# A change to a kernel

A Trainium2 kernel in raw Bass. Each change is traced through the code before it is run; then its result is given, and at the end why.

## The inputs

From the reference program:

~~~python
D_MODEL = 1024
BATCH = 1
SEQ = 512
DEPTH = 2
RET_HEADS = 4
RET_DK = 128
RET_DV = 256
RET_CHUNK = 128
SWA_Q_HEADS = 16
SWA_KV_HEADS = 2
SWA_HEAD_DIM = 64
WINDOW = 128
SWA_BLOCK = 128
D_FF = 2816
ROPE_THETA = 10000.0
NORM_EPS = 1e-6
MAX_POS_OFFSET = 1024
N_MOD = 9
RET_QK_WIDTH = RET_HEADS * RET_DK
RET_V_WIDTH = RET_HEADS * RET_DV
SWA_Q_WIDTH = SWA_Q_HEADS * SWA_HEAD_DIM
SWA_KV_WIDTH = SWA_KV_HEADS * SWA_HEAD_DIM
IN_SPLITS = (RET_QK_WIDTH, RET_QK_WIDTH, RET_V_WIDTH, RET_V_WIDTH, SWA_Q_WIDTH, SWA_KV_WIDTH, SWA_KV_WIDTH, D_MODEL, D_MODEL)
IN_COLS = sum(IN_SPLITS)
kernel_name = 'hybrid_retention_swa_macaron_adaln'
_drawn_inputs = setup_inputs
def setup_inputs(seed: int = 0) -> dict:
    key = jax.random.key(seed)
    ks = jax.random.split(key, 20)
    f32 = jnp.float32
    def dense(k, shape, fan_in, mult=1.0):
        return jax.random.normal(k, shape, f32) * (mult * fan_in ** -0.5)
    def gains(k, shape):
        return 1.0 + 0.05 * jax.random.normal(k, shape, f32)
    x = jax.random.normal(ks[0], (BATCH, SEQ, D_MODEL), f32)
    c = jax.random.normal(ks[1], (BATCH, D_MODEL), f32)
    offset = jax.random.randint(ks[2], (BATCH, 1), 0, MAX_POS_OFFSET, dtype=jnp.int32)
    positions = (offset + jnp.arange(SEQ, dtype=jnp.int32)[None, :]).astype(jnp.int32)
    return {
        'x': x,
        'c': c,
        'positions': positions,
        'norm_ffn1': gains(ks[3], (DEPTH, D_MODEL)),
        'norm_mix': gains(ks[4], (DEPTH, D_MODEL)),
        'norm_ffn2': gains(ks[5], (DEPTH, D_MODEL)),
        'final_norm': gains(ks[6], (D_MODEL,)),
        'w_ada': dense(ks[7], (DEPTH, D_MODEL, N_MOD * D_MODEL), D_MODEL, 0.5),
        'b_ada': 0.02 * jax.random.normal(ks[8], (DEPTH, N_MOD * D_MODEL), f32),
        'ffn1_w_up': dense(ks[9], (DEPTH, D_MODEL, 2 * D_FF), D_MODEL),
        'ffn1_w_down': dense(ks[10], (DEPTH, D_FF, D_MODEL), D_FF),
        'ffn2_w_up': dense(ks[11], (DEPTH, D_MODEL, 2 * D_FF), D_MODEL),
        'ffn2_w_down': dense(ks[12], (DEPTH, D_FF, D_MODEL), D_FF),
        'w_in': dense(ks[13], (DEPTH, D_MODEL, IN_COLS), D_MODEL),
        'sinks': jax.random.normal(ks[14], (DEPTH, SWA_Q_HEADS), f32),
        'w_branch_ret': dense(ks[15], (DEPTH, RET_V_WIDTH, D_MODEL), RET_V_WIDTH),
        'w_branch_swa': dense(ks[16], (DEPTH, SWA_Q_WIDTH, D_MODEL), SWA_Q_WIDTH),
        'w_out': dense(ks[17], (DEPTH, D_MODEL, D_MODEL), D_MODEL),
    }
def setup_inputs(seed=0):
    import zlib
    import numpy as np
    out = dict(_drawn_inputs(seed))
    spreads = {}
    factors = {'norm_ffn1': 5.276, 'norm_mix': 3.673, 'norm_ffn2': 5.129, 'sinks': 38.052}
    for name, (base, spread) in spreads.items():
        noise = np.random.default_rng([zlib.crc32(name.encode()), seed]).standard_normal(out[name].shape)
        drawn = base * np.exp(spread * noise) if base else spread * noise
        out[name] = jnp.asarray(drawn.astype(out[name].dtype))
    for name, factor in factors.items():
        out[name] = (out[name] * factor).astype(out[name].dtype)
    return out
~~~

## The kernel

This version passes the check below. Parts that the changes do not touch are left out, as marked.

~~~python
import numpy as np
import concourse.bass as bass
from concourse import mybir
from contextlib import ExitStack, contextmanager
D, T, DEPTH, P = 1024, 512, 2, 128
FF = 2816
KT = D // P
TT = T // P
FT = FF // P
HALF = FT // 2
RH, DV = 4, 256
QH, HD = 16, 64
EPS = 1e-6
MOD_TILES = 9 * KT
RQ, RK, RG, SQ, SK, SV, GR, GS = 0, 4, 16, 24, 32, 33, 34, 42
RV_COL = 1024
UP_UNIT, DOWN_UNIT = KT * P, HALF * P
HALF_PAIRS = HALF + KT // 2
# ... lines 19 to 25 left out
OUT0 = GATE_R0 + KT
FFN2 = OUT0 + KT // 2
LAYER_PAIRS = FFN2 + FFN_PAIRS
# ... lines 29 to 35 stand in the diff
LAYER_SPLITS = 4 * KT
LAYER_ROPES = 1 + 4 * RH
LAYER_SIDES = 1 + 6 * RH
ADDED = KT - 2
H_IN_A = 2 * KT - HALF
# ... lines 41 to 47 stand in the diff
C2 = float(np.array(int(C2), np.uint32).view(np.float32))
C3 = float(np.float32(TWO_PI - C1 - C2))
ROUND = 12582912.0
MASKED = -1e30
K_ID, K_COL = 0, P
K_FOLD = K_COL + 8
K_DECAY = K_FOLD + P
K_MASK = K_DECAY + RH * T
K_ALL = K_MASK + 2 * T
# ... lines 57 to 60 left out
    for col, half in ((0, 64), (2, 32)):
# ... lines 62 to 73 left out
    for half in range(2):
# ... lines 75 to 79 left out
def decoder(nc, x, c, positions, norm_ffn1, norm_mix, norm_ffn2, final_norm, w_ada, b_ada,
            ffn1_w_up, ffn1_w_down, ffn2_w_up, ffn2_w_down, w_in, sinks, w_branch_ret,
            w_branch_swa, w_out, consts, out):
    F, R, I32 = mybir.dt.float32, mybir.dt.float32r, mybir.dt.int32
    ACT, ALU, AX = mybir.ActivationFunctionType, mybir.AluOpType, mybir.AxisListType
    ctx = ExitStack()
    with ctx:
        def sb(name, shape, dtype):
            return ctx.enter_context(nc.sbuf_tensor("sb_" + name, shape, dtype))
        def sem(name):
            return ctx.enter_context(nc.semaphore(name))
        XV = sb("x_or_values", [P, KT, T], F)
        Hhi, Hlo = sb("h_hi", [P, KT, T], R), sb("h_lo", [P, KT, T], R)
        Ahi, Alo = sb("a_hi", [P, 2 * KT, T], R), sb("a_lo", [P, 2 * KT, T], R)
        raw = [sb(f"raw{s}", [P, DOWN_UNIT], F) for s in range(2)]
        Whi = [sb(f"w_hi{s}", [P, DOWN_UNIT], R) for s in range(2)]
        Wlo = [sb(f"w_lo{s}", [P, DOWN_UNIT], R) for s in range(2)]
        K = sb("consts", [P, K_ALL], F)
        cos_r, sin_r = sb("cos_r", [P, T], F), sb("sin_r", [P, T], F)
        cos_s, sin_s = sb("cos_s", [P, T], F), sb("sin_s", [P, T], F)
        pos_i, pos_f = sb("pos_i", [P, T], I32), sb("pos_f", [P, T], F)
        vcols = sb("vector_cols", [P, 64 + 2 * MOD_TILES], F)
        c_act = sb("c_act", [P, KT], F)
        mod = sb("mod", [P, MOD_TILES], F)
        gain = sb("gain", [P, KT], F)
        half_gate = sb("half_gate", [P, KT], F)
        sink = sb("sinks", [P, DEPTH * QH], F)
        sm = sb("small", [P, 128], F)
        scratch = sb("scratch", [P, 12544], F)
        def view(at, n):
            return scratch[:, at:at + n]
        squares = view(0, 1024).rearrange("p (s t) -> p s t", s=2)
        square_sum = view(1024, T)
# ... lines 113 to 119 stand in the diff
        shift_acc = [view(10496 + P * n, P) for n in range(4)]
        rstd_row = view(3584, 512)
        side, work = view(6400, 512), view(6912, 512)
# ... lines 123 to 133 stand in the diff
        sv_cur = view(2432, 256).rearrange("p (t d) -> p t d", d=HD)
        v_cur = view(2688, 1024).rearrange("p (t e) -> p t e", e=DV)
        sq = view(3712, 1024).rearrange("p (s t) -> p s t", s=2)
# ... lines 137 to 142 left out
        ident, ones = K[:, K_ID:K_ID + P], K[:, K_COL + 4:K_COL + 5]
        fold_rows = K[:, K_FOLD:K_FOLD + P]
        rstd = sm[:, 0:16]
        rs_t, rs_v = sm[:, 16:32], sm[:, 32:48]
# ... lines 147 to 152 stand in the diff
        pO = ctx.enter_context(nc.psum_tensor("ps_o", [P, T], F))
        pS = ctx.enter_context(nc.psum_tensor("ps_small", [P, T], F))
# ... lines 155 to 168 stand in the diff
        cols_ps, cols_done, c_done = sem("cols_ps"), sem("cols_done"), sem("c_done")
        xt_ps, xt_done = sem("xt_ps"), sem("xt_done")
        pos_done, ang_done_r, ang_done_s, tables_done = sem("pos_done"), sem("ang_done_r"), sem("ang_done_s"), sem("tables_done")
        sq_ready, sq_used, ss_ready, rstd_ready, rb_ready = sem("sq_ready"), sem("sq_used"), sem("ss_ready"), sem("rstd_ready"), sem("rb_ready")
        gain_ready, gx_hi, gx_lo, h_used = sem("gain_ready"), sem("gx_hi"), sem("gx_lo"), sem("h_used")
        shift_read, shift_made, shift_ps, shift_cols, scaled = sem("shift_read"), sem("shift_made"), sem("shift_ps"), sem("shift_cols"), sem("scaled")
        row_ready = sem("row_ready")
        key_biased, sv_biased, sv_ps = sem("key_biased"), sem("sv_biased"), sem("sv_ps")
        t_ready, split_hi, split_lo = sem("t_ready"), sem("split_hi"), sem("split_lo")
        act_hi, act_lo = sem("act_hi"), sem("act_lo")
        x_out, x_back = sem("x_out"), sem("x_back")
        v_ps, v_mean, v_done = sem("v_ps"), sem("v_mean"), sem("v_done")
        sv_done, k_zero, k_done = sem("sv_done"), sem("k_zero"), sem("k_done")
        swapped, rope_done = sem("swapped"), sem("rope_done")
        key_in, head_in = sem("key_in"), sem("head_in")
        scores, max_ready, exp_ready, p_ready = sem("scores"), sem("max_ready"), sem("exp_ready"), sem("p_ready")
        pt_ps, pt_act, pt_dve, o_ps, o_hi, o_done = (sem(n) for n in ("pt_ps", "pt_act", "pt_dve", "o_ps", "o_hi", "o_done"))
# ... lines 186 to 192 stand in the diff
        in_v = w_in.rearrange("l (k p) (m c) -> l m p k c", p=P, c=P)
        rv_v = w_in.rearrange("l (j k p) n -> l j p k n", p=P, k=2)
        sq_v = {n: w.rearrange("l (k p) (m c) -> l m p k c", p=P, c=P)
                for n, w in (("ret", w_branch_ret), ("swa", w_branch_swa), ("out", w_out))}
        ada_v = w_ada.rearrange("l (s k p) (j c) -> l j s p k c", p=P, s=2, c=256)
# ... lines 198 to 215 left out
        def pair_no(l, off):
            return l * LAYER_PAIRS + off
# ... lines 218 to 226 left out
        MOD_COL = {"ffn1": 0, "mix": 3 * KT, "ffn2": 6 * KT}
# ... lines 228 to 237 left out
        def normalised(name, k):
            if name != "mix" and k < H_IN_A:
                return Ahi[:, HALF + k, :], Alo[:, HALF + k, :]
            return Hhi[:, k, :], Hlo[:, k, :]
# ... lines 242 to 253 left out
        def angles(eng, st, col, n, ang, tmp):
            def op(out, in0, *a):
                st.mark(eng.tensor_scalar(out, in0, *a))
                st.wait()
            op(ang, pos_f[:, :], K[:, K_COL + col:K_COL + col + 1], None, ALU.mult)
            op(n, ang, 1.0 / TWO_PI, ROUND, ALU.mult, ALU.add)
            op(n, n, ROUND, None, ALU.subtract)
            for part in (C1, C2, C3):
                op(tmp, n, part, None, ALU.mult)
                st.mark(eng.tensor_tensor(ang, ang, tmp, ALU.subtract))
                st.wait()
            return eng.tensor_scalar(ang, ang, float(np.float32(-3.1415925)), float(np.float32(3.1415925)), ALU.max, ALU.min)
        @block.sync
# ... lines 267 to 299 stand in the diff
                    for s in range(2):
                        load(b0 + HALF + j, s, down_v[f][l, half, 2 * j + s], HALF)
# ... lines 302 to 312 stand in the diff
                load(pair_no(l, KV_PAIR), 1, in_v[l, SV])
                for j in range(2 * V_PAIRS):
                    if j == 4:
                        sp.wait_ge(sq_ready, 3 * KT * l + 2 * KT)
                        sp.dma_start(x_spill, XV[:, :, :].rearrange("p k t -> p (k t)")).then_inc(x_out, 16)
                    at = RV_COL + T * (j // 4)
# ... lines 319 to 343 left out
            for n in range(TT):
                sp.wait_ge(o_first, n + 1)
                sp.wait_ge(o_last, n + 1)
                sp.dma_start(out[0].rearrange("(t p) d -> p t d", p=P)[:, n, :], out_tok[:, n, :]).then_inc(stored, 16)
            sp.wait_ge(stored, 16 * TT)
# ... lines 349 to 358 stand in the diff
                    pool.wait_ge(sq_used, ADDED * no + k - 1)
                pool.sem_inc(carrier["pool"], 1)
                pool.tensor_tensor(square_sum, square_sum, squares[:, k % 2, :], ALU.add).then_inc(sq_used, 1)
            def shift_products(l, name, b, p, ready, value, between=lambda: None):
                pool.wait_ge(ready, value)
                pool.sem_inc(carrier["pool"], 1)
                for s in range(2):
                    if s:
                        between()
                    no, acc = shift_no(l, name) + 2 * p + s, shift_acc[2 * p + s]
# ... lines 369 to 373 left out
                    pool.tensor_tensor(shift_tmp.rearrange("p (k c) -> p k c", c=P), raw[s][:, 0:UP_UNIT].rearrange("p (k c) -> p k c", c=P),
                                       shift, ALU.mult).then_inc(shift_read, 1)
                    pool.wait_ge(shift_read, no + 1)
                    pool.sem_inc(carrier["pool"], 1)
                    for n in (UP_UNIT // 2, UP_UNIT // 4):
                        st.mark(pool.tensor_tensor(shift_tmp[:, 0:n], shift_tmp[:, 0:n], shift_tmp[:, n:2 * n], ALU.add))
# ... lines 380 to 389 stand in the diff
                shift_products(l, "mix", pair_no(l, KV_PAIR), 0, mod_done, fold_no(l, MIX_FOLD) + 2,
                               lambda: add_squares(3 * l + 1, ADDED))
                pool.wait_ge(ss_ready, 3 * l + 2)
                pool.sem_inc(carrier["pool"], 1)
# ... lines 394 to 425 left out
                with pool.If(l < DEPTH - 1):
                    shift_products(l + 1, "ffn1", pair_no(l + 1, 0), 1, mod_done, fold_no(l, NEXT_FOLD) + 2)
# ... lines 428 to 435 stand in the diff
                act.activation(Whi[s][:, 0:n], raw[s][:, 0:n], ACT.Copy).then_inc(hi_ready, 1)
            def square(no, k, s, ready, value):
                act.wait_ge(ready, value)
                if not isinstance(no, int):
                    act.wait_ge(ss_ready, no)
                if not isinstance(k, int) or k >= 3:
# ... lines 442 to 447 stand in the diff
                    act.dma_start(ada_raw[s], ada_v[l, q, s]).then_inc(ada_in[s], 16)
            def load_next_layers_job(l, n):
# ... lines 450 to 456 left out
            def scaled_hi(no, k):
                act.wait_ge(gain_ready, no + 1)
                act.activation(Hhi[:, k, :], XV[:, k, :], ACT.Copy, scale=gain[:, bass.ds(k, 1)]).then_inc(gx_hi, 1)
# ... lines 460 to 501 left out
            def ffn(l, f):
                name, first = FFN[f]
                for half in range(2):
                    b0, g0 = pair_no(l, first + half * HALF_PAIRS), gated_no(l, first + half * HALF_PAIRS)
                    a0 = FT * (2 * l + f) + HALF * half
                    q0 = FIRST_JOBS + HALF_JOBS * half
                    def up(i, n_next, load=None):
                        b, g = b0 + i, g0 + i
                        act.wait_ge(unit_done, 2 * b + 3)
                        act.wait_ge(bank_free[1], g + 1)
                        act.activation(side, pA[0][:, :], ACT.Silu).then_inc(bank_free[0], 1)
                        split_weights(b + 1, 0, n_next)
                        if load:
                            load(l, i)
                        split_weights(b + 1, 1, n_next)
# ... lines 517 to 523 stand in the diff
                    else:
                        own = None if f else (lambda l, i: load_job(l, q0 + i))
# ... lines 526 to 555 left out
            def exps(no, w):
                act.wait_ge(max_ready, no + 1)
                act.activation(exp_sink[w], sink_d[w], ACT.Exp)
                for n in range(4):
                    p = probs[w][:, 256 * n:256 * (n + 1)]
                    last = act.activation(p, p, ACT.Exp, bias=neg_m[w][:, n:n + 1], scale=HD ** -0.5,
                                          accum_out=row_sum[w][:, n:n + 1])
                last.then_inc(exp_ready, 1)
            def probs_out(no):
                act.wait_ge(pt_ps, 2 * no + 1)
                act.activation(probs_t[:, 0:T], pM[:, 2, :], ACT.Copy).then_inc(pt_act, 1)
            def swa_out(no, tile):
                act.wait_ge(o_ps, no + 1)
                act.activation(Ahi[:, KT + tile, :], pO[:, :], ACT.Copy).then_inc(o_hi, 1)
# ... lines 570 to 588 stand in the diff
                def hi(*ks):
                    for k in ks:
# ... lines 591 to 709 left out
        def _(dve):
            st = Steps(dve, dve_step)
            dve.sem_inc(lo_ready, 2)
            for s in range(2):
                dve.sem_inc(bank_free[s], 1)
            for own in (rope_done, mod_done, o_done, act_lo, mg_lo):
# ... lines 716 to 726 stand in the diff
                dve.wait_ge(hi_ready, 2 * b + s + 1)
                if shifts is not None:
                    dve.wait_ge(shift_read, shifts + s + 1)
                dve.tensor_tensor(Wlo[s][:, 0:n], raw[s][:, 0:n], Whi[s][:, 0:n].bitcast(F), ALU.subtract).then_inc(lo_ready, 1)
            def ada_sum_job(l, q, slot):
                no = job_no(l, q)
                for k in range(KT):
                    s, col = k // 4, c_act[:, k:k + 1]
                    if k % 4 == 0:
                        dve.wait_ge(ada_in[s], 16 * (no + 1))
                    if k == 0:
                        ins = dve.tensor_scalar(ada_acc, ada_raw[0][:, 0, :], col, None, ALU.mult)
# ... lines 739 to 751 left out
            def ada_store(fold, q, n, bias):
                dve.wait_ge(ada_fold, fold + 1)
                for a in range(4):
                    rows = slice(32 * a, 32 * (a + 1))
# ... lines 756 to 766 stand in the diff
                for _ in range(3):
                    chain += [
                        lambda: dve.tensor_tensor(a, y, y, ALU.mult),
                        lambda: dve.scalar_tensor_tensor(a, a, -0.5, v, ALU.mult, ALU.mult),
                        lambda: dve.scalar_tensor_tensor(y, a, 1.5, y, ALU.add, ALU.mult),
                    ]
                if last_scale:
                    chain += [lambda: dve.tensor_scalar(y, y, last_scale, None, ALU.mult)]
                for op in chain[:-1]:
                    st.mark(op())
                    st.wait()
                chain[-1]().then_inc(rstd_ready, 1)
# ... lines 779 to 782 left out
            def scaled_lo(no, k):
                dve.wait_ge(gx_hi, KT * no + k + 1)
                dve.scalar_tensor_tensor(Hlo[:, k, :], XV[:, k, :], gain[:, bass.ds(k, 1)], Hhi[:, k, :].bitcast(F),
                                         ALU.mult, ALU.subtract).then_inc(gx_lo, 1)
# ... lines 787 to 800 left out
            def first_pairs(l, f):
# ... lines 802 to 808 left out
                def value(p):
# ... lines 810 to 815 left out
                def rest(p):
                    dve.wait_ge(act_hi, a0 + p + 1)
                    dve.tensor_tensor(Alo[:, p, :], work, Ahi[:, p, :].bitcast(F), ALU.subtract).then_inc(act_lo, 1)
                def tile(k):
                    norm_tile(l, name, k)
                def lo(k):
# ... lines 822 to 829 stand in the diff
                lo(0)
                split_weights(b0 + 1, 0, UP_UNIT, shift_no(l, name) + 2)
# ... lines 832 to 864 left out
            def ffn(l, f):
                name, first = FFN[f]
                for half in range(2):
# ... lines 868 to 870 left out
                    def up(i, n_next, jobs=None):
                        b, g = b0 + i, g0 + i
                        split_weights(b + 1, 0, n_next)
                        dve.wait_ge(unit_done, 2 * b + 4)
                        dve.wait_ge(bank_free[0], g + 2)
                        dve.wait_ge(act_lo, a0 + i + 1)
                        dve.tensor_tensor(work, side, pA[1][:, :], ALU.mult).then_inc(bank_free[1], 1)
                        split_weights(b + 1, 1, n_next)
                        dve.wait_ge(act_hi, a0 + i + 1)
                        dve.tensor_tensor(Alo[:, i, :], work, Ahi[:, i, :].bitcast(F), ALU.subtract).then_inc(act_lo, 1)
                        if jobs:
                            jobs(i)
                    def own_job(n):
                        n = HALF_JOBS * half + n
                        ada_sum_job(l, FIRST_JOBS + n, n)
                    def next_layers_job(n):
# ... lines 887 to 894 stand in the diff
                        up(HALF - 1, DOWN_UNIT, None if f else (lambda n: own_job(n - 1)))
                        if f == 0:
# ... lines 897 to 903 left out
                    else:
                        own = None if f else own_job
# ... lines 906 to 940 left out
            def rope(no, side_no, ps, cos, sin, outs, s=None):
                dve.wait_ge(swapped, side_no + 1)
                dve.wait_ge(rope_done, no + 1)
                first = dve.tensor_tensor(work, ps[:, :], cos[:, :], ALU.mult)
# ... lines 945 to 977 left out
            def probs_out(no):
                dve.wait_ge(pt_ps, 2 * no + 2)
                dve.tensor_copy(probs_t[:, T:2 * T], pM[:, 3, :]).then_inc(pt_dve, 1)
# ... lines 981 to 1017 stand in the diff
                def tile(k):
                    norm_tile(l, "mix", k)
                def lo(k):
# ... lines 1021 to 1188 left out
            dve.wait_ge(rstd_ready, 4 * DEPTH + 1)
            for n in range(TT):
                dve.wait_ge(y_first, n + 1)
                dve.tensor_scalar(out_tok[:, n, 0:T], pM[:, n, :], rstd[:, n:n + 1], None, ALU.mult).then_inc(o_first, 1)
        @block.tensor
# ... lines 1194 to 1200 stand in the diff
                                    ident[0:MOD_TILES, 0:MOD_TILES])
            last.then_inc(cols_ps, 1)
# ... lines 1203 to 1209 stand in the diff
            def sum_squares(no):
                for part, tile in enumerate((square_sum, squares[:, 1, :])):
                    if part == 0:
                        pe.wait_ge(sq_used, ADDED * (no + 1))
                    else:
                        pe.wait_ge(sq_ready, KT * no + KT)
                    for t in range(TT):
# ... lines 1217 to 1245 stand in the diff
                pe.matmul(bank, Whi[s][:, w], lo, start=False, stop=False)
                return pe.matmul(bank, Wlo[s][:, w], hi, start=False, stop=last)
            def h_tile(k):
# ... lines 1249 to 1251 left out
            def start_unit(b, g, s):
                pe.wait_ge(lo_ready, 2 * b + s + 3)
                pe.wait_ge(bank_free[s], g + 1)
            def unit(b, g, s, tiles, at=0, n=KT, waits={}, used=(), after={}):
                start_unit(b, g, s)
                for k in range(n):
                    if k in waits:
                        pe.wait_ge(*waits[k])
                    last = product(pA[s][:, :], s, k, *tiles(at + k), k == 0, k == n - 1)
                    if k in used:
                        last.then_inc(h_used, 1)
                    if k in after:
                        after[k]()
                last.then_inc(unit_done, 1)
# ... lines 1266 to 1280 left out
            def spread_rstd(no, bank, at):
                pe.wait_ge(rstd_ready, no + 1)
                for t in range(TT):
# ... lines 1284 to 1290 stand in the diff
                    b0, g0 = pair_no(l, first + half * HALF_PAIRS), gated_no(l, first + half * HALF_PAIRS)
                    a0 = FT * (2 * l + f) + HALF * half
# ... lines 1293 to 1303 stand in the diff
                        for s in range(2):
                            unit(b0 + i, g0 + i, s, tile)
                    def down(j, between=lambda: None):
# ... lines 1307 to 1512 left out
~~~

## The check

Each version is built for the chip and then run in the instruction-level simulator with its race detector on. The run must end, and the outputs must be finite and agree with the reference within bounds. A version can fail by a data race, a semaphore race, a deadlock, NaN or inf, wrong values, a read of memory that it has not written, or a refusal by the build. The simulator fills memory that was never written with NaN and refuses most reads of bytes that still belong to an earlier tile. The race detector takes semaphore waits and drains, with what follows from them, as order. Queue order serves between TensorE's matmuls and transposes, except in the row-tile case below; on another engine it does not order a compute instruction's write after an earlier compute instruction's read, whatever the distance. It also counts as data races, when nothing orders them, two engines on one PSUM bank and 32-partition quadrant, reads included; two matmuls from different row tiles of one tiling mode into one bank and quadrant; and two Pool instructions in which different Q7 cores both read or both write the same 16 partitions, the cores being counted from each operand's start partition. A wait on an engine's compute instruction covers its earlier compute instructions. Most reads of SBUF or PSUM bytes last written under another tensor's name are refused, padding included.

## Change 1, to the kernel above

~~~diff
--- before.py
+++ after.py
@@ -29,7 +29,7 @@
 UNGATED = V_PAIRS
 LAYER_GATED = LAYER_PAIRS - UNGATED
 JOBS, FIRST_JOBS = 36, 8
-PE_JOBS, DVE_JOBS = (0, 3, 6), (1, 2, 4, 5, 7)
+FIRST_PE, FIRST_BUFS = 4, 9
 HALF_JOBS = (JOBS - FIRST_JOBS) // 2
 GATE_JOBS, MIX_JOBS = HALF - 2, HALF + 4
 FOLDS = 4
@@ -41,7 +41,7 @@
 LAYER_SHIFTS = 10
 LAYER_USED = 2 + (KT - 1) + 2
 LAG = 3
-LAYER_STEPS = 158
+LAYER_STEPS, FIRST_PAIR_STEPS = 158, 13
 TWO_PI = 6.283185307179586
 C1 = 6.28125
 C2 = float(np.float32(TWO_PI - C1).view(np.uint32) & 0xFFFFF000)
@@ -113,7 +113,7 @@
         merged_ret = view(0, 4096).rearrange("p (k t) -> p k t", t=T)
         ada_raw = [view(at, 1024).rearrange("p (k c) -> p k c", c=256) for at in (4096, 5120)]
         ada_acc = view(6144, 256)
-        first_acc = [view(at, 256) for at in (6144, 6400, 6656, 6912, 7168)]
+        scale_acc, shift_sum = pos_i[:, :].bitcast(F), view(7424, KT * P)
         ada_turned = view(8960, 256)
         ada_part = view(9216, 8 * 28)
         shift_tmp = view(9472, 1024)
@@ -123,11 +123,10 @@
         tbuf = [view(7424 + 512 * s, 512) for s in range(3)]
         xtok = view(0, 4096).rearrange("p (t d) -> p t d", d=D)
         vec_rows = view(6400, 384).rearrange("p (a c) -> p a c", c=P)
+        xn = view(0, 4096).rearrange("p (k t) -> p k t", t=T)
         out_tok = view(0, 4096).rearrange("p (t d) -> p t d", d=D)
-        first_raw = [[m.rearrange("p (k c) -> p k c", c=256) for m in two] for two in (
-            [view(4096, 1024), view(5120, 1024)], [view(8448, 1024), view(9472, 1024)], [view(10496, 1024), view(11520, 1024)],
-            [view(2048, 1024), view(3072, 1024)],
-            [raw[0][:, 0:1024], raw[1][:, 0:1024]])]
+        first_raw = [view(at, D) for at in (4096, 5120, 8448)] + [K[:, K_DECAY + D * n:K_DECAY + D * (n + 1)] for n in range(3)] + [
+            view(at, D) for at in (9472, 10496, 11520)]
         k_all = view(0, 1280).rearrange("p (v t) -> p v t", v=2)
         k_cur = view(1280, 640)
         sv_all = view(1920, 512).rearrange("p (t v d) -> p v t d", v=2, d=HD)
@@ -147,6 +146,7 @@
         smax, neg_m, sink_d, row_sum, exp_sink, rden = (
             [sm[:, 48 + 8 * n + 4 * s:52 + 8 * n + 4 * s] for s in range(2)] for n in range(6))
         neg_mean = sm[:, 96:112]
+        ssq = sm[:, 116:116 + TT]
         shift_col = sm[:, 112:116]
         pA = [ctx.enter_context(nc.psum_tensor(f"ps_proj{s}", [P, T], F)) for s in range(2)]
         pM = ctx.enter_context(nc.psum_tensor("ps_mid", [P, 4, T], F))
@@ -155,14 +155,15 @@
         last_banks = [pA[0], pA[1], pO, pS]
         pC, pU = pM[:, 3, :], pM[:, 2, 0:4]
         x_spill = nc.dram_tensor("x_spill", [P, KT * T], F, kind="Internal").ap()
-        const_in, x_in, tables_in = sem("const_in"), sem("x_in"), sem("tables_in")
+        const_in, vec_in, x_in, tables_in = sem("const_in"), sem("vec_in"), sem("x_in"), sem("tables_in")
         landed = [sem("landed0"), sem("landed1")]
         hi_ready, lo_ready = sem("hi_ready"), sem("lo_ready")
         unit_done = sem("unit_done")
         bank_free = [sem("bank_free0"), sem("bank_free1")]
-        first_in = [sem(f"first_in{q}") for q in range(FIRST_JOBS)]
-        first_used, first_step, first_sum, first_col, first_mod = (
-            sem(n) for n in ("first_used", "first_step", "first_sum", "first_col", "first_mod"))
+        first_in = [sem(f"first_in{n}") for n in range(2 * KT)]
+        first_used, first_step, scale_sum, shift_sum_done, scale_col, scale_mod, first_col, first_mod = (
+            sem(n) for n in ("first_used", "first_step", "scale_sum", "shift_sum_done", "scale_col", "scale_mod", "first_col", "first_mod"))
+        c_ps, ssq_done, xt_act, xn_done = sem("c_ps"), sem("ssq_done"), sem("xt_act"), sem("xn_done")
         ada_in, ada_used, ada_step = [sem("ada_in0"), sem("ada_in1")], sem("ada_used"), sem("ada_step")
         ada_turn, ada_part_done = sem("ada_turn"), sem("ada_part_done")
         ada_fold, mod_done = sem("ada_fold"), sem("mod_done")
@@ -186,7 +187,7 @@
         st_ps, st_done, y_ps, ysq, ysum, y_free, var_ps = (sem(n) for n in ("st_ps", "st_done", "y_ps", "ysq", "ysum", "y_free", "var_ps"))
         mg_ready, mg_hi, mg_lo = sem("mg_ready"), sem("mg_hi"), sem("mg_lo")
         z_ready, y_first, y_last, o_first, o_last, stored = (sem(n) for n in ("z_ready", "y_first", "y_last", "o_first", "o_last", "stored"))
-        carrier = {"pool": sem("pool_carrier"), "dve": sem("dve_carrier")}
+        carrier = {"sp": sem("sp_carrier"), "pool": sem("pool_carrier"), "dve": sem("dve_carrier")}
         dve_step, act_step, pool_step = sem("dve_step"), sem("act_step"), sem("pool_step")
         up_v = [w.rearrange("l (k p) (g m c) -> l g m p k c", p=P, g=2, c=P) for w in (ffn1_w_up, ffn2_w_up)]
         down_v = [w.rearrange("l (h k p) (m c) -> l h m p k c", p=P, h=2, c=P) for w in (ffn1_w_down, ffn2_w_down)]
@@ -267,33 +268,20 @@
         def _(sp):
             sp.dma_start(K[:, 0:K_DECAY], consts[:, 0:K_DECAY]).then_inc(const_in, 16)
             sp.dma_start(vec_rows[0:8, 0, :], c.rearrange("b (k p) -> (b k) p", p=P)).then_inc(const_in, 16)
-            for n, w in enumerate((norm_ffn1, norm_mix, norm_ffn2)):
-                sp.dma_start(vec_rows[8 + 16 * n:24 + 16 * n, 0, :], w.rearrange("l (k p) -> (l k) p", p=P)).then_inc(const_in, 16)
-            sp.dma_start(vec_rows[56:64, 0, :], final_norm.rearrange("(k p) -> k p", p=P)).then_inc(const_in, 16)
-            for l in range(DEPTH):
-                sp.dma_start(vec_rows[0:MOD_TILES, 1 + l, :], b_ada[l].rearrange("(k p) -> k p", p=P)).then_inc(const_in, 16)
-            sp.dma_start(pos_i[:, :], positions.broadcast_to([P, T])).then_inc(const_in, 16)
             sp.dma_start(xtok[:, :, :], x[0].rearrange("(t p) d -> p t d", p=P)).then_inc(x_in, 16)
-            for q in range(FIRST_JOBS):
-                if q == 3:
-                    sp.wait_ge(xt_ps, KT)
-                elif q == 5:
-                    sp.wait_ge(first_used, 1)
-                elif q > 5:
-                    sp.wait_ge(first_sum, q - 5)
-                for half in range(2):
-                    sp.dma_start(first_raw[q % 5][half], ada_v[0, q, half]).then_inc(first_in[q], 16)
-            def load(b, s, src, k=KT):
+            def load(b, s, src, k=KT, carried=False):
                 sp.wait_ge(lo_ready, 2 * b + s + 1)
+                if carried:
+                    sp.sem_inc(carrier["sp"], 1)
                 sp.dma_start(raw[s][:, 0:k * P].rearrange("p (k c) -> p k c", k=src.shape[1]), src).then_inc(landed[s], 16)
             def ffn_loads(l, f, half):
                 name, first = FFN[f]
                 b0 = pair_no(l, first + half * HALF_PAIRS)
-                def up(i, b):
+                def up(i, b, carried=False):
                     for s in range(2):
-                        load(b, s, up_v[f][l, s, HALF * half + i])
+                        load(b, s, up_v[f][l, s, HALF * half + i], carried=carried)
                 if f or half:
-                    up(0, b0)
+                    up(0, b0, True)
                 with sp.Fori(1, HALF) as i:
                     up(i, b0 + i)
                 with sp.Fori(0, KT // 2) as j:
@@ -302,11 +290,20 @@
             def tables():
                 sp.dma_start(K[:, K_DECAY:], consts[:, K_DECAY:]).then_inc(tables_in, 16)
                 sp.dma_start(sink[:, :], sinks.rearrange("l h -> (l h)").unsqueeze(0).broadcast_to([P, DEPTH * QH])).then_inc(tables_in, 16)
+            for s in range(2):
+                load(0, s, up_v[0][0, s, 0])
+            for n in range(2 * KT):
+                at = D if n < KT else 0
+                if n >= FIRST_BUFS:
+                    sp.wait_ge(first_used, n - FIRST_BUFS + 1)
+                    sp.wait_ge(first_step, n - FIRST_BUFS + 1)
+                sp.dma_start(first_raw[n % FIRST_BUFS], w_ada[0][P * (n % KT):P * (n % KT + 1), at:at + D]).then_inc(first_in[n], 16)
+            sp.wait_ge(first_step, 2 * KT - 2)
             tables()
-            sp.wait_ge(first_sum, 3)
             with sp.Fori(0, DEPTH) as l:
-                for s in range(2):
-                    load(pair_no(l, 0), s, up_v[0][l, s, 0])
+                with sp.If(l > 0):
+                    for s in range(2):
+                        load(pair_no(l, 0), s, up_v[0][l, s, 0], carried=True)
                 ffn_loads(l, 0, 0)
                 ffn_loads(l, 0, 1)
                 load(pair_no(l, KV_PAIR), 0, in_v[l, SK])
@@ -349,10 +346,12 @@
         @block.gpsimd
         def _(pool):
             st = Steps(pool, pool_step)
-            pool.wait_ge(const_in, 16 * 9)
+            pool.wait_ge(const_in, 16 * 2)
+            pool.wait_ge(vec_in, 16 * (5 + DEPTH))
             pool.tensor_copy(pos_f[:, :], pos_i[:, :]).then_inc(pos_done, 1)
             pool.wait_ge(pos_done, 1)
-            angles(pool, st, 0, cos_r[:, :], sin_r[:, :], tbuf[0]).then_inc(ang_done_r, 1)
+            angles(pool, st, 0, cos_r[:, :], sin_r[:, :], work).then_inc(ang_done_r, 1)
+            angles(pool, st, 2, cos_s[:, :], sin_s[:, :], work).then_inc(ang_done_s, 1)
             def add_squares(no, k):
                 pool.wait_ge(sq_ready, KT * no + k + 1)
                 if k > 1:
@@ -380,10 +379,6 @@
                         st.wait()
                         pool.sem_inc(carrier["pool"], 1)
                     pool.tensor_tensor(acc, shift_tmp[:, 0:P], shift_tmp[:, P:2 * P], ALU.add).then_inc(shift_made, 1)
-            for k in range(1, 1 + ADDED):
-                add_squares(0, k)
-            for p in range(2):
-                shift_products(0, "ffn1", 0, p, first_mod, 1)
             with st.loop(0, DEPTH, LAYER_SHIFTS * 2) as l:
                 for k in range(1, ADDED):
                     add_squares(3 * l + 1, k)
@@ -428,8 +423,14 @@
         @block.scalar
         def _(act):
             st = Steps(act, act_step)
-            act.wait_ge(cols_done, 1)
-            act.activation(c_act[:, :], vcols[:, 0:KT], ACT.Silu).then_inc(c_done, 1)
+            for n, w in enumerate((norm_ffn1, norm_mix, norm_ffn2)):
+                act.dma_start(vec_rows[8 + 16 * n:24 + 16 * n, 0, :], w.rearrange("l (k p) -> (l k) p", p=P)).then_inc(vec_in, 16)
+            act.dma_start(vec_rows[56:64, 0, :], final_norm.rearrange("(k p) -> k p", p=P)).then_inc(vec_in, 16)
+            for l in range(DEPTH):
+                act.dma_start(vec_rows[0:MOD_TILES, 1 + l, :], b_ada[l].rearrange("(k p) -> k p", p=P)).then_inc(vec_in, 16)
+            act.dma_start(pos_i[:, :], positions.broadcast_to([P, T])).then_inc(vec_in, 16)
+            act.wait_ge(c_ps, 1)
+            act.activation(c_act[:, :], pO[:, 0:KT], ACT.Silu).then_inc(c_done, 1)
             def split_weights(b, s, n):
                 act.wait_ge(landed[s], 16 * (b + 1))
                 act.wait_ge(unit_done, 2 * b + s + 1)
@@ -442,6 +443,9 @@
                     act.wait_ge(sq_used, ADDED * no + k - 2)
                 to = square_sum if isinstance(k, int) and k == 0 else squares[:, s, :]
                 act.activation(to, XV[:, k, :], ACT.Square).then_inc(sq_ready, 1)
+            def copy_x(k):
+                act.wait_ge(xt_ps, k + 1)
+                act.activation(XV[:, k, :], pA[k % 2][:, :], ACT.Copy).then_inc(xt_act, 1)
             def load_job(l, q):
                 for s in range(2):
                     act.wait_ge(ada_used, 2 * job_no(l, q) + s + 1)
@@ -517,7 +521,14 @@
                         act.wait_ge(bank_free[1], g + 2)
                         act.activation(Ahi[:, i, :], work, ACT.Copy).then_inc(act_hi, 1)
                     if half == 0:
-                        first_pairs(l, f, (lambda: None) if f else (lambda: load_job(l, q0)))
+                        if f:
+                            first_pairs(l, f, lambda: None)
+                        else:
+                            with act.If(l > 0):
+                                first_pairs(l, f, lambda: load_job(l, q0))
+                            with act.If(l < 1):
+                                up(0, UP_UNIT)
+                                up(1, UP_UNIT, lambda l, i: load_job(l, q0))
                         with act.Fori(2, HALF - 1) as i:
                             up(i, UP_UNIT, (lambda l, i: load_next_layers_job(l, i - 2)) if f else (lambda l, i: load_job(l, q0 + i - 1)))
                         up(HALF - 1, DOWN_UNIT, None if f else (lambda l, i: load_job(l, q0 + i - 1)))
@@ -570,19 +581,31 @@
             def ret_hi(l, k):
                 act.wait_ge(t_ready, LAYER_SPLITS * l + NORM_SPLIT["ret"] + k + 1)
                 act.activation(Ahi[:, k, :], tbuf[0], ACT.Copy).then_inc(split_hi, 1)
-            act.wait_ge(xt_ps, KT)
-            for k in range(KT):
-                square(0, k, k % 2, xt_done, k + 1)
-            for n, (cos, sin, col, done) in enumerate(((cos_r, sin_r, 1, ang_done_r), (cos_s, sin_s, 3, ang_done_s))):
+            act.wait_ge(x_in, 16)
+            for t in range(TT):
+                act.activation(Hhi[:, 2 * t:2 * t + 2, :].rearrange("p a t -> p (a t)"), xtok[:, t, :], ACT.Square,
+                               accum_out=ssq[:, t:t + 1]).then_inc(ssq_done, 1)
+                if t > 0:
+                    copy_x(2 * t - 1)
+            copy_x(KT - 1)
+            for s in range(2):
+                split_weights(0, s, UP_UNIT)
+            def trig(n, cos, sin, col, done):
                 act.wait_ge(done, 1)
                 st.mark(act.activation(cos[:, :], sin[:, :], ACT.Abs))
                 st.wait()
                 act.activation(cos[:, :], cos[:, :], ACT.Sin, scale=-1.0, bias=K[:, K_COL + 5:K_COL + 6])
                 act.activation(sin[:, :], sin[:, :], ACT.Sin, scale=K[:, K_COL + col:K_COL + col + 1]).then_inc(tables_done, 1)
-            for s in range(2):
-                split_weights(0, s, UP_UNIT)
+            trig(0, cos_r, sin_r, 1, ang_done_r)
+            act.wait_ge(gain_ready, 1)
             for k in range(KT):
-                scaled_hi(0, k)
+                act.wait_ge(xn_done, k + 1)
+                act.activation(xn[:, k, :], xn[:, k, :], ACT.Copy, scale=gain[:, k:k + 1]).then_inc(t_ready, 1)
+            trig(1, cos_s, sin_s, 3, ang_done_s)
+            act.wait_ge(first_mod, 1)
+            for k in range(KT):
+                act.wait_ge(t_ready, k + 1)
+                act.activation(normalised("ffn1", k)[0], xn[:, k, :], ACT.Identity, bias=mod[:, k:k + 1]).then_inc(split_hi, 1)
             with act.Fori(0, DEPTH) as l:
                 ffn(l, 0)
                 b = pair_no(l, KV_PAIR)
@@ -716,11 +739,12 @@
                 dve.sem_inc(own, 1)
             dve.sem_inc(ada_used, 2)
             dve.sem_inc(y_free, 2)
+            for own, n in ((gx_hi, KT), (gx_lo, KT), (sq_ready, KT), (sq_used, ADDED), (ss_ready, 1), (shift_read, 4), (shift_made, 4),
+                           (shift_ps, 2), (shift_cols, 2), (scaled, 2), (row_ready, 1), (h_used, 2)):
+                dve.sem_inc(own, n)
             dve.wait_ge(cols_ps, 1)
             dve.tensor_copy(vcols[:, :], pS[:, 0:64 + 2 * MOD_TILES]).then_inc(cols_done, 1)
-            dve.wait_ge(pos_done, 1)
-            angles(dve, st, 2, cos_s[:, :], sin_s[:, :], tbuf[1]).then_inc(ang_done_s, 1)
-            for k in range(KT):
+            for k in range(0, KT, 2):
                 dve.wait_ge(xt_ps, k + 1)
                 dve.tensor_copy(XV[:, k, :], pA[k % 2][:, :]).then_inc(xt_done, 1)
             def split_weights(b, s, n, shifts=None):
@@ -756,11 +780,11 @@
                     last = dve.tensor_tensor(mod[rows, 2 * q:2 * (q + n)], pC[rows, 0:8 * n].rearrange("p (x a) -> p x a", a=4)[:, :, a],
                                              vcols[rows, bass.ds(64 + bias, 2 * n)], ALU.add)
                 last.then_inc(mod_done, 1)
-            def rstd_of(n, scale, ready, value, last_scale=None):
+            def rstd_of(n, scale, ready, value, last_scale=None, sums=None):
                 y, a, v = rstd[:, 0:n], rs_t[:, 0:n], rs_v[:, 0:n]
                 dve.wait_ge(ready, value)
                 chain = [
-                    lambda: dve.tensor_scalar(v, pS[:, 0:n], scale, EPS, ALU.mult, ALU.add),
+                    lambda: dve.tensor_scalar(v, pS[:, 0:n] if sums is None else sums, scale, EPS, ALU.mult, ALU.add),
                     lambda: dve.tensor_scalar(y.bitcast(I32), v.bitcast(I32), 1, None, ALU.logical_shift_right),
                     lambda: dve.tensor_scalar(y.bitcast(I32), y.bitcast(I32), -1.0, float(0x5F3759DF), ALU.mult, ALU.add),
                 ]
@@ -822,8 +846,6 @@
                     norm_lo(l, name, k)
                 rstd_of(TT, 1.0 / D, ss_ready, stage_no(l, name) + 1)
                 dve.wait_ge(rb_ready, 4 * l + NORM_NO[name] + 1)
-                if f == 0:
-                    dve.wait_ge(ang_done_r, 1)
                 tile(0)
                 copy_shifts(l, name, 0)
                 tile(1)
@@ -887,8 +909,16 @@
                         with dve.If(l < DEPTH - 1):
                             ada_sum_job(l, JOBS + n, n)
                     if half == 0:
-                        first_pairs(l, f)
-                        if f == 0:
+                        if f:
+                            first_pairs(l, f)
+                        else:
+                            with dve.If(l > 0):
+                                made = st.made
+                                first_pairs(l, f)
+                                assert st.made - made == FIRST_PAIR_STEPS
+                            with dve.If(l < 1):
+                                up(0, UP_UNIT)
+                                up(1, UP_UNIT)
                             own_job(0)
                         with st.loop(2, HALF - 1, 0) as i:
                             up(i, UP_UNIT, (lambda n: next_layers_job(n - 2)) if f else (lambda n: own_job(n - 1)))
@@ -981,37 +1011,47 @@
             def swa_out(no, tile):
                 dve.wait_ge(o_hi, no + 1)
                 dve.tensor_tensor(Alo[:, KT + tile, :], pO[:, :], Ahi[:, KT + tile, :].bitcast(F), ALU.subtract).then_inc(o_done, 1)
+            rstd_of(TT, 1.0 / D, ssq_done, TT, sums=ssq)
             dve.wait_ge(c_done, 1)
-            made, step = 0, {}
-            for jobs in (DVE_JOBS[0:2], DVE_JOBS[2:4], DVE_JOBS[4:]):
-                for q in jobs:
-                    dve.wait_ge(first_in[q], 32)
-                for k in range(KT):
-                    for q in jobs:
-                        acc, col, tile = first_acc[DVE_JOBS.index(q)], c_act[:, k:k + 1], first_raw[q % 5][k // 4][:, k % 4, :]
-                        if k == 0:
-                            ins = dve.tensor_scalar(acc, tile, col, None, ALU.mult)
-                        else:
-                            dve.wait_ge(first_step, step[q])
-                            ins = dve.scalar_tensor_tensor(acc, tile, col, acc, ALU.mult, ALU.add)
-                        if k < KT - 1:
-                            ins.then_inc(first_step, 1)
-                            made += 1
-                            step[q] = made
-                        else:
-                            ins.then_inc(first_sum, 1)
-            dve.wait_ge(first_col, 1)
-            dve.tensor_tensor(mod[:, 0:2 * FIRST_JOBS], pM[:, 3, 0:2 * FIRST_JOBS], vcols[:, 64:64 + 2 * FIRST_JOBS],
-                              ALU.add).then_inc(first_mod, 1)
-            dve.wait_ge(first_mod, 1)
+            def first_sum(n, acc, tile, done):
+                col = c_act[:, n % KT:n % KT + 1]
+                dve.wait_ge(first_in[n], 16)
+                if n == 0:
+                    dve.wait_ge(pos_done, 1)
+                if n % KT == 0:
+                    ins = dve.tensor_scalar(acc, tile, col, None, ALU.mult)
+                else:
+                    dve.wait_ge(first_step, n)
+                    ins = dve.scalar_tensor_tensor(acc, tile, col, acc, ALU.mult, ALU.add)
+                ins.then_inc(done if n % KT == KT - 1 else first_step, 1)
+                if n == KT - 1:
+                    dve.wait_ge(done, 1)
+                    dve.sem_inc(first_step, 1)
+            dve.wait_ge(rb_ready, 1)
+            for k in range(KT):
+                dve.wait_ge(xt_act if k % 2 else xt_done, k // 2 + 1)
+                dve.tensor_tensor(xn[:, k, :], XV[:, k, :], pO[:, :], ALU.mult).then_inc(xn_done, 1)
+                first_sum(k, scale_acc, first_raw[k][:, FIRST_PE * P:], scale_sum)
+            dve.wait_ge(scale_col, 1)
+            dve.wait_ge(cols_done, 1)
+            dve.tensor_tensor(mod[:, KT:2 * KT], pM[:, 3, 0:KT], vcols[:, 64 + KT:64 + 2 * KT], ALU.add).then_inc(scale_mod, 1)
+            dve.wait_ge(scale_mod, 1)
             gain_of(0, "ffn1", 0)
             for k in range(KT):
-                scaled_lo(0, k)
-                if k < 2:
-                    split_weights(0, k, UP_UNIT, 0)
+                first_sum(KT + k, shift_sum, first_raw[(KT + k) % FIRST_BUFS], shift_sum_done)
+                if k in (2, 5):
+                    split_weights(0, k // 5, UP_UNIT)
+            dve.wait_ge(first_col, 1)
+            dve.tensor_tensor(mod[:, 0:KT], pM[:, 2, 0:KT], vcols[:, 64:64 + KT], ALU.add).then_inc(first_mod, 1)
+            dve.wait_ge(first_mod, 1)
+            for k in range(KT):
+                hi, lo = normalised("ffn1", k)
+                dve.wait_ge(split_hi, k + 1)
+                dve.scalar_tensor_tensor(lo, xn[:, k, :], mod[:, k:k + 1], hi.bitcast(F), ALU.add, ALU.subtract).then_inc(split_lo, 1)
             dve.wait_ge(tables_in, 32)
             st.mark(dve.tensor_scalar(sink[:, :], sink[:, :], -1.0, None, ALU.mult))
             st.wait()
+            dve.sem_inc(dve_step, FIRST_PAIR_STEPS)
             with st.loop(0, DEPTH, LAYER_STEPS) as l:
                 ffn(l, 0)
                 b, g = pair_no(l, KV_PAIR), gated_no(l, KV_PAIR)
@@ -1194,7 +1234,9 @@
         def _(pe):
             pe.sem_inc(unit_done, 2)
             pe.sem_inc(y_ps, 1)
-            pe.wait_ge(const_in, 16 * 9)
+            pe.wait_ge(const_in, 16 * 2)
+            pe.transpose(pO[:, 0:KT], vec_rows[0:KT, 0, :], ident[0:KT, 0:KT]).then_inc(c_ps, 1)
+            pe.wait_ge(vec_in, 16 * (5 + DEPTH))
             pe.transpose(pS[:, 0:64], vec_rows[0:64, 0, :], ident[0:64, 0:64])
             for n in range(DEPTH):
                 last = pe.transpose(pS[:, 64 + MOD_TILES * n:64 + MOD_TILES * (n + 1)], vec_rows[0:MOD_TILES, 1 + n, :],
@@ -1203,7 +1245,7 @@
             pe.wait_ge(x_in, 16)
             for k in range(KT):
                 if k >= 2:
-                    pe.wait_ge(xt_done, k - 1)
+                    pe.wait_ge(xt_act if k % 2 else xt_done, k // 2)
                 for t in range(TT):
                     last = pe.transpose(pA[k % 2][:, P * t:P * (t + 1)], xtok[:, t, P * k:P * (k + 1)], ident)
                 last.then_inc(xt_ps, 1)
@@ -1217,29 +1259,6 @@
                         last = pe.matmul(pS[:, t:t + 1], tile[:, P * t:P * (t + 1)], ones,
                                          start=(part == t == 0), stop=(part == 1), skip_group_check=True)
                 last.then_inc(ss_ready, 1)
-            def first_job(q):
-                pe.wait_ge(c_done, 1)
-                pe.wait_ge(first_in[q], 32)
-                for k in range(KT):
-                    for half in range(2):
-                        last = pe.matmul(pM[:, 3, 2 * q + half:2 * q + half + 1],
-                                         first_raw[q % 5][k // 4][:, k % 4, P * half:P * (half + 1)], c_act[:, k:k + 1],
-                                         start=(q == k == half == 0), stop=(k == KT - 1), skip_group_check=True)
-                last.then_inc(first_used, 1)
-            def first_columns(n):
-                pe.wait_ge(first_sum, n + 1)
-                at = 2 * DVE_JOBS[n]
-                for half in range(2):
-                    last = pe.matmul(pM[:, 3, at + half:at + half + 1], first_acc[n][:, P * half:P * (half + 1)],
-                                     ones, start=False, stop=True, skip_group_check=True)
-                return last
-            for q in PE_JOBS[0:2]:
-                first_job(q)
-            for n in range(2):
-                first_columns(n)
-            first_job(PE_JOBS[2])
-            for n in range(2, 4):
-                first_columns(n)
             def product(bank, s, k, hi, lo, first, last):
                 w = slice(P * k, P * (k + 1))
                 pe.matmul(bank, Whi[s][:, w], hi, start=first, stop=False)
@@ -1284,7 +1303,28 @@
                     last = pe.matmul(bank[:, P * t:P * (t + 1)], rstd[:, at + t:at + t + 1].broadcast_to([P, P]), ident,
                                      start=True, stop=True)
                 return last
-            first_columns(4).then_inc(first_col, 1)
+            def first_columns(bank, at, acc):
+                for m in range(at, KT):
+                    last = pe.matmul(bank[:, m:m + 1], acc[:, P * (m - at):P * (m - at + 1)], ones, start=(m == 0), stop=True,
+                                     skip_group_check=True)
+                return last
+            pe.wait_ge(c_done, 1)
+            spread_rstd(0, pO, 0).then_inc(rb_ready, 1)
+            for k in range(KT):
+                pe.wait_ge(first_in[k], 16)
+                for m in range(FIRST_PE):
+                    last = pe.matmul(pM[:, 3, m:m + 1], first_raw[k][:, P * m:P * (m + 1)], c_act[:, k:k + 1], start=(k == m == 0),
+                                     stop=(k == KT - 1), skip_group_check=True)
+                last.then_inc(first_used, 1)
+                pe.wait_ge(xt_done, KT // 2)
+                pe.matmul(pM[:, 0, :], ident, XV[:, 0, :], start=True, stop=True)
+            pe.wait_ge(scale_sum, 1)
+            first_columns(pM[:, 3, :], FIRST_PE, scale_acc).then_inc(scale_col, 1)
+            for k in range(KT):
+                pe.wait_ge(first_in[KT + k], 16)
+                pe.matmul(pM[:, 0, :], ident, XV[:, 0, :], start=True, stop=True)
+            pe.wait_ge(shift_sum_done, 1)
+            first_columns(pM[:, 2, :], 0, shift_sum).then_inc(first_col, 1)
             def ffn(l, f):
                 name, first = FFN[f]
                 for half in range(2):
@@ -1293,11 +1333,33 @@
                     q0 = FIRST_JOBS + HALF_JOBS * half
                     def tile(k):
                         return normalised(name, k)
-                    if half == 0:
+                    def deferred_pairs():
                         first_pair(l, name, b0, g0)
                         unit(b0 + 1, g0 + 1, 0, h_tile)
                         shift_sums(l, name, 1)
                         unit(b0 + 1, g0 + 1, 1, h_tile, used=range(H_IN_A, KT - 1))
+                    def pair_by_tile():
+                        for s in range(2):
+                            start_unit(b0, g0, s)
+                        for k in range(KT + LAG):
+                            if k < KT:
+                                pe.wait_ge(split_lo, k + 1)
+                                last = product(pA[0][:, :], 0, k, *tile(k), k == 0, k == KT - 1)
+                                if k == KT - 1:
+                                    last.then_inc(unit_done, 1)
+                            if k >= LAG:
+                                last = product(pA[1][:, :], 1, k - LAG, *tile(k - LAG), k == LAG, k == KT + LAG - 1)
+                        last.then_inc(unit_done, 1)
+                    if half == 0:
+                        if f:
+                            deferred_pairs()
+                        else:
+                            with pe.If(l > 0):
+                                deferred_pairs()
+                            with pe.If(l < 1):
+                                pair_by_tile()
+                                for s in range(2):
+                                    unit(b0 + 1, g0 + 1, s, tile)
                         for s in range(2):
                             unit(b0 + 2, g0 + 2, s, tile, waits={k: (split_lo, LAYER_SPLITS * l + NORM_SPLIT[name] + k + 1) for k in range(KT)})
                     with pe.Fori(0 if half else 3, HALF) as i:
~~~

### Trace

1. The hunks in order.
- Constants: `FIRST_PE, FIRST_BUFS = 4, 9` replace the job lists; `FIRST_PAIR_STEPS` = 13.
- Views: `scale_acc` aliases `pos_i`; `shift_sum` is scratch 7424–8447; `xn` is scratch 0–4095; `first_raw` becomes nine 1024-column buffers, three of them in `K` from `K_DECAY`; `ssq` is `sm` 116–119.
- Semaphores: `vec_in`, 16 of `first_in`, `scale_sum`, `shift_sum_done`, `scale_col`, `scale_mod`, `c_ps`, `ssq_done`, `xt_act`, `xn_done`, and a carrier for sync.
- Sync: the vector loads leave; pair 0's weights and 16 row-block loads come, then `tables()` behind a new wait.
- Pool: both angle sets; the first squares and shift products leave.
- Scalar: vector DMAs, squares with `accum_out`, odd x copies, `xn` scaling, shift added; a special first pair.
- Vector: semaphore credits, even x copies, rstd from `ssq`, `first_sum`, `mod` columns, lo splits.
- Tensor: early transpose of c into `pO`, `first_columns`, keep-busy matmuls into `pM` bank 0, `pair_by_tile`.

2. Sizes. `pos_i` is [P, 512] and `first_raw[k][:, FIRST_PE * P:]` is 1024 − 512 = 512 columns, so `scale_acc` fits. `K_ALL - K_DECAY` = 4·512 + 2·512 = 3072 columns, exactly three buffers of 1024. The scratch buffers are 4096–5119, 5120–6143, 8448–9471, 9472–10495, 10496–11519 and 11520–12543, inside 12544. `vec_rows` ends at 6784 and `work` is 6912–7423, so neither overlaps them.

3. Does `scale_acc` overwrite positions still being read? Pool's `tensor_copy(pos_f, pos_i)` increments `pos_done`, and `first_sum` has `if n == 0: dve.wait_ge(pos_done, 1)`. That closes it.

4. Is `xn` written over x tokens still in use? `xn[:, 0, :]` covers part of `xtok[:, 0, :]`. Vector first waits `ssq_done` TT (inside `rstd_of`), which covers the squares, then `rb_ready` 1, whose matmuls follow all transposes of `xtok` on the tensor queue. A wait on an engine's compute instruction covers its earlier compute instructions, so both readers are finished. The second operand, `XV[:, k, :]`, waits `xt_act` or `xt_done` at `k // 2 + 1`: k = 0 needs 1, k = 7 needs 4, matching four copies per engine.

5. PSUM. `pO` holds c columns, read by scalar before `c_done`; `spread_rstd(0, pO, 0)` comes after `pe.wait_ge(c_done, 1)`. Bank 3 of `pM` opens with `start=(k == m == 0)`, which clears the bank's bits; columns 4–7 come from `first_columns` with `start=(m == 0)`, never true at m = 4..7, so their first matmul overwrites, as the Trainium skill states for a clear bit. Vector reads bank 3 only after `scale_col`; the tensor engine then touches banks 0 and 2. Clean.

6. First wait cycle. Tensor needs `c_done` (scalar, after `c_ps`) and `rstd_ready` (vector, after `ssq_done` 4 and the even copies). Scalar's `copy_x(2 * t - 1)` needs tiles the transposes can reach: tile 3 needs `xt_act` 1, tile 4 needs `xt_done` 2. The chain moves. Scalar's later `gain_ready` waits on vector, which needs `scale_col`, which needs `first_in[0..7]`; sync issues those nine loads without any wait on scalar. No cycle is seen.

7. Count of `first_step`. Vector's increments: n = 0..6 add one each, giving 7. At n = 7 `done` is `scale_sum`, and then `dve.wait_ge(done, 1)` and `dve.sem_inc(first_step, 1)` give 8. Then n = 8 gives 9, n = 9 gives 10, n = 13 gives 14, n = 14 gives 15. n = 15 increments `shift_sum_done` instead. The consumer wait `first_step, n` agrees: n = 9 waits 9, n = 14 waits 14, n = 15 waits 15. So value v means sums 0..v−1 have finished.

8. Reuse inside the ring. Load n = 9 needs `first_used` 1 and `first_step` 1, so buffer 0 is finished by both readers. Load 12 needs 4 of each: sum 3 finished, buffer 3. Load 15 needs 7: sum 6 finished, buffer 6. All right; `first_used` reaches 8, above the largest request of 7.

9. Now the table load. Which second-round loads sit in `K`? Indices 3, 4, 5 are the `K` buffers, so n = 12, 13, 14 with 14 % 9 = 5, `K` columns `K_DECAY + 2048` to `K_DECAY + 3071`. Sync then runs `sp.wait_ge(first_step, 2 * KT - 2)`, that is 14, and `tables()` issues `sp.dma_start(K[:, K_DECAY:], consts[:, K_DECAY:])`. By step 7, 14 is reached when sum 13 finishes. Sum 14 itself brings 15.

10. Does anything else order sum 14 before that DMA? Vector after n = 13 (k = 5) runs `split_weights(0, 1, UP_UNIT)`, waits `first_in[14]`, and only then reads `first_raw[5]`. Sync has no wait on `first_in`, `shift_sum_done` or `first_step` 15 before `tables()`. Its own earlier waits are 7 at most. The read of `K` by vector and the DMA write are therefore unordered.

11. The DMA of n = 14 into the same columns is also not awaited by sync before `tables()`. The Trainium skill says two DMAs through one engine or queue are not ordered and only the completion semaphore is, so this is a second unordered pair, write against write. If the table data lands first, either shift row 6 sums decay constants or the table keeps weights.

12. Remaining places. Sums 12 and 13 are covered by 14. The tensor engine's second loop only waits `first_in[KT + k]` and multiplies `ident` with `XV`, so it reads no `K` table columns and orders nothing for sync. The credits match the skipped first trip: `gx_hi` and `gx_lo` KT, `sq_used` ADDED, `ss_ready` 1. `FIRST_PAIR_STEPS` is guarded by an assert whose deciding lines are partly omitted; it has no bearing on step 10. `pair_by_tile` waits `split_lo` k + 1 per tile and both banks through `start_unit`.

13. Forecast: the builder should accept the operands, and no wait cycle appears. Value 14 is one short of the last `K` buffer's reader, and no printed line orders that pair on any schedule; wrong values would only be a consequence. The race detector should report a data race on `K` between the table DMA and either sum 14 or the load that feeds it.

Verdict before the run: it fails with a data race (chance of passing: 5 in 100).

### Result

The version failed with a data race.

~~~text
RaceCondition: Single-core race (core 0)
WRITE(sb_consts) without proper synchronization with prior op WRITE(sb_consts) that updates first_in14 to 16, but this WRITE only waited on first_in14 >= 0. Both are SDMA packets (numbered per (queue, engine) ring, over the whole run, in the order their producers registered them): prior is packets on HWDGE queue of SP (qSPDynamicHW) engines 0,1,2,3,4,5,6,7,8,9,10,11,12,13,14,15 (#19 on engine 0); current is packets on HWDGE queue of SP (qSPDynamicHW) engines 0,1,2,3,4,5,6,7,8,9,10,11,12,13,14,15 (#21 on engine 0): same ring (engine 0), but no packet from #19 up to (not including) #21 carries D [cut]
Prior Instruction I-85 :  SP DMACopy wait:S[first_step]>=6 out=[dt.float32@sb_consts_set+2312:[[3336, 128], [1, 1024]]] in=[dt.float32@in_w_ada_set+7077888:[[9216, 128], [1, 1024]]] queue=qSPDynamicHW mode=Copy oob_is_err=True cce_op=AluOpType.bypass single_packet=False ant_dge_precooked=True  update:S[first_in14]+=16
Current Instruction I-90 :  SP DMACopy wait:S[first_step]>=14 out=[dt.float32@sb_consts_set+264:[[3336, 128], [1, 3072]]] in=[dt.float32@in_consts_set+264:[[3336, 128], [1, 3072]]] queue=qSPDynamicHW mode=Copy oob_is_err=True cce_op=AluOpType.bypass single_packet=False ant_dge_precooked=True  update:S[tables_in]+=16
~~~

## Trying a fix

Steps 9 to 11 found this. I-90 is the table load waiting for `first_step` 14; I-85 is load n = 14, whose `first_in14` only sum 14 awaits. That sum raises `first_step` to 15, so sync must wait for `2 * KT - 1`. The message is cut inside its ring explanation.

~~~diff
--- before.py
+++ after.py
@@ -299,5 +299,5 @@
                     sp.wait_ge(first_step, n - FIRST_BUFS + 1)
                 sp.dma_start(first_raw[n % FIRST_BUFS], w_ada[0][P * (n % KT):P * (n % KT + 1), at:at + D]).then_inc(first_in[n], 16)
-            sp.wait_ge(first_step, 2 * KT - 2)
+            sp.wait_ge(first_step, 2 * KT - 1)
             tables()
             with sp.Fori(0, DEPTH) as l:
~~~

Value 15 comes only when sum 14 finishes, after its wait for `first_in[14]`, so both the load and the read of `K` precede the table DMA. Sum 14 now also needs `split_weights(0, 1, UP_UNIT)`, whose weights sync loaded earlier, so no cycle appears. Fifteen is exactly the final count. The larger risk is a second fault in the new opening or its credits, which this early race hid. Chance of passing: 72 in 100.

The patched version passed the check.

The run confirms that waiting for 15 orders the table load behind load 14 and its reader; the patched version was not run on a chip. It cures the fault. It gives up the overlap of the table load with sum 14 and the split before it. The cause's "only sum 14 awaits" is false: the tensor engine's `pe.wait_ge(first_in[KT + k], 16)` awaits it too, but sync never waits on that. The try's "Sum 14 now also needs" is false as well: the vector engine ran `split_weights(0, 1, UP_UNIT)` before sum 14 already, and it is the table load that now also needs it. No other printed place needs the repair.

## Why change 1 failed

The rule is the Trainium skill's on DMA: sharing an engine or queue does not order a later DMA's write after an earlier DMA's write, and only the full completion semaphore shows that the data has landed. A reader's count may stand in for it if that reader waited for it, directly or through another engine's count. Before the change no ring buffer lay in `K`, so `tables()` shared no bytes with the first `w_ada` loads. A chip could be harmed: the mask table could keep weights, or a shift sum could read mask constants (not run).

The trace in hindsight. Steps 7, 9, 10 and 11 decided it: the value 14 counts sums 0 to 13, and step 11 gives the write pair that the message reports.

Step 6 is false in "those nine loads": `first_in[0..7]` are eight. Step 11 is false in "If the table data lands first, either shift row 6 sums decay constants or the table keeps weights". With the table first, the later load leaves weights in the table; sum 14 reads table data only if the table lands after the load and before the read is over. The shared columns hold mask constants, not decay constants, since `K_MASK` is `K_DECAY + 2048`.

The patched version passed, which settles in the simulator the doubts about `FIRST_PAIR_STEPS`, whose lines are partly left out, and about the remaining waits. The read pair of step 10 is ordered there too.

To carry over. When a buffer ring borrows space that a later DMA fills, find every ring load in that space, and check that the later DMA's wait can pass only after those loads have landed and their readers have finished.
